# Forming the first Strassen-type weight combination of each feed-forward slab by accumulating DMA instead of a VectorE add

A Trainium2 kernel in Tile, reviewed for correctness before it was run.

## The reference

~~~python
import math
import jax, jax.numpy as jnp
from jax import lax
import numpy as np
D_MODEL = 2048
BATCH = 1
SEQ = 256
DEPTH = 2
N_A_LAYERS = DEPTH // 2
N_B_LAYERS = DEPTH - N_A_LAYERS
MEM_LEN = 256
MEM_HEADS = 4
MEM_HEAD_DIM = 128
MEM_WIDTH = MEM_HEADS * MEM_HEAD_DIM
MIX_WIDTH = D_MODEL
POOL_WIDTH = MIX_WIDTH - MEM_WIDTH
POOL_WINDOWS = (2, 4, 8, 16)
N_POOL_GROUPS = len(POOL_WINDOWS)
POOL_GROUP = POOL_WIDTH // N_POOL_GROUPS
DIFF_HEAD_DIM = 64
DIFF_V_DIM = 2 * DIFF_HEAD_DIM
DIFF_HEADS = POOL_WIDTH // DIFF_V_DIM
DIFF_QK_WIDTH = DIFF_HEADS * DIFF_HEAD_DIM
DIFF_V_WIDTH = DIFF_HEADS * DIFF_V_DIM
KV_WIDTH = 2 * DIFF_QK_WIDTH + DIFF_V_WIDTH
ROPE_THETA = 500000.0
ROPE_DIM = DIFF_HEAD_DIM // 4
D_FF = 4 * D_MODEL
Q_BLOCK = 128
EPS = 1e-6
NEG_INF = -1e30
kernel_name = 'yoco_pool_diffattn_memory_hybrid'
def rms_norm(x, g):
    xf = x.astype(jnp.float32)
    y = xf * lax.rsqrt(jnp.mean(xf * xf, axis=-1, keepdims=True) + EPS)
    return (y * g.astype(jnp.float32)).astype(x.dtype)
def rope_tables(seq):
    pos = jnp.arange(seq, dtype=jnp.float32)
    inv = ROPE_THETA ** (-(jnp.arange(ROPE_DIM // 2, dtype=jnp.float32) * 2.0) / ROPE_DIM)
    ang = pos[:, None] * inv[None, :]
    return jnp.cos(ang), jnp.sin(ang)
def partial_rope(t, cos, sin):
    half = ROPE_DIM // 2
    c = cos[None, :, None, :].astype(t.dtype)
    s = sin[None, :, None, :].astype(t.dtype)
    r1, r2, rest = t[..., :half], t[..., half:ROPE_DIM], t[..., ROPE_DIM:]
    return jnp.concatenate([r1 * c - r2 * s, r1 * s + r2 * c, rest], axis=-1)
def causal_multiscale_pool(u):
    B, S, _ = u.shape
    groups = u.astype(jnp.float32).reshape(B, S, N_POOL_GROUPS, POOL_GROUP)
    csum = jnp.cumsum(groups, axis=1)
    t = jnp.arange(S)
    outs = []
    for g, w in enumerate(POOL_WINDOWS):
        cg = csum[:, :, g]
        lag = jnp.pad(cg, ((0, 0), (w, 0), (0, 0)))[:, :S]
        count = jnp.minimum(t + 1, w).astype(jnp.float32)[None, :, None]
        outs.append((cg - lag) / count)
    mean = jnp.stack(outs, axis=2)
    return (mean - groups).astype(u.dtype)
def memory_cross_attention(q, mem, mem_norm_g, w_mem_kv, mq_g, mk_g):
    B, S, _ = q.shape
    M = mem.shape[1]
    mkv = rms_norm(mem, mem_norm_g) @ w_mem_kv
    k = mkv[..., :MEM_WIDTH].reshape(B, M, MEM_HEADS, MEM_HEAD_DIM)
    v = mkv[..., MEM_WIDTH:].reshape(B, M, MEM_HEADS, MEM_HEAD_DIM)
    q = rms_norm(q.reshape(B, S, MEM_HEADS, MEM_HEAD_DIM), mq_g)
    k = rms_norm(k, mk_g)
    s = jnp.einsum('bqhd,bkhd->bhqk', q, k).astype(jnp.float32) * (MEM_HEAD_DIM ** -0.5)
    p = jax.nn.softmax(s, axis=-1).astype(v.dtype)
    o = jnp.einsum('bhqk,bkhd->bqhd', p, v)
    return o.reshape(B, S, MEM_WIDTH)
def differential_attention(q1, q2, k1, k2, v, lam):
    B, S, H, dk = q1.shape
    dv = v.shape[-1]
    nb = S // Q_BLOCK
    scale = dk ** -0.5
    key_pos = jnp.arange(S)
    def blockify(t):
        return t.reshape(B, nb, Q_BLOCK, H, dk).transpose(1, 0, 2, 3, 4)
    def one_block(args):
        q1b, q2b, start = args
        q_pos = start + jnp.arange(Q_BLOCK)
        mask = key_pos[None, :] <= q_pos[:, None]
        def probs(qb, k):
            s = jnp.einsum('bqhd,bkhd->bhqk', qb, k).astype(jnp.float32) * scale
            return jax.nn.softmax(jnp.where(mask, s, NEG_INF), axis=-1)
        a = probs(q1b, k1) - lam * probs(q2b, k2)
        return jnp.einsum('bhqk,bkhd->bqhd', a.astype(v.dtype), v)
    starts = jnp.arange(nb) * Q_BLOCK
    out = lax.map(one_block, (blockify(q1), blockify(q2), starts))
    return out.transpose(1, 0, 2, 3, 4).reshape(B, S, H, dv)
def shared_kv(x, kv_norm, w_kv, k_norm, cos, sin):
    B, S, _ = x.shape
    kv = rms_norm(x, kv_norm) @ w_kv
    k1 = kv[..., :DIFF_QK_WIDTH].reshape(B, S, DIFF_HEADS, DIFF_HEAD_DIM)
    k2 = kv[..., DIFF_QK_WIDTH:2 * DIFF_QK_WIDTH].reshape(B, S, DIFF_HEADS, DIFF_HEAD_DIM)
    v = kv[..., 2 * DIFF_QK_WIDTH:].reshape(B, S, DIFF_HEADS, DIFF_V_DIM)
    k1 = partial_rope(rms_norm(k1, k_norm), cos, sin)
    k2 = partial_rope(rms_norm(k2, k_norm), cos, sin)
    return k1, k2, v
def squared_relu_mlp(h, w1, w2):
    z = jax.nn.relu(h @ w1)
    return (z * z) @ w2
def setup_inputs(seed: int = 0) -> dict:
    key = jax.random.key(seed)
    ks = jax.random.split(key, 20)
    f32 = jnp.float32
    def nrm(k, shape, scale):
        return jax.random.normal(k, shape, f32) * scale
    def gain(k, shape, noise=0.02):
        return 1.0 + noise * jax.random.normal(k, shape, f32)
    return {
        'x': nrm(ks[0], (BATCH, SEQ, D_MODEL), 1.0),
        'mem': nrm(ks[1], (BATCH, MEM_LEN, D_MODEL), 1.0),
        'mix_norm': gain(ks[2], (DEPTH, D_MODEL)),
        'w_in': nrm(ks[3], (DEPTH, D_MODEL, MIX_WIDTH), D_MODEL ** -0.5),
        'w_out': nrm(ks[4], (DEPTH, MIX_WIDTH, D_MODEL), 0.5 * MIX_WIDTH ** -0.5),
        'mem_norm': gain(ks[5], (DEPTH, D_MODEL)),
        'w_mem_kv': nrm(ks[6], (DEPTH, D_MODEL, 2 * MEM_WIDTH), D_MODEL ** -0.5),
        'mem_q_norm': gain(ks[7], (DEPTH, MEM_HEAD_DIM)),
        'mem_k_norm': gain(ks[8], (DEPTH, MEM_HEAD_DIM)),
        'ffn_norm': gain(ks[9], (DEPTH, D_MODEL)),
        'w_ff1': nrm(ks[10], (DEPTH, D_MODEL, D_FF), D_MODEL ** -0.5),
        'w_ff2': nrm(ks[11], (DEPTH, D_FF, D_MODEL), 0.5 * D_FF ** -0.5),
        'pool_w': nrm(ks[12], (N_A_LAYERS, N_POOL_GROUPS, POOL_GROUP, POOL_GROUP), POOL_GROUP ** -0.5),
        'pool_scale': gain(ks[13], (N_A_LAYERS, POOL_WIDTH), 0.1),
        'kv_norm': gain(ks[14], (D_MODEL,)),
        'w_kv': nrm(ks[15], (D_MODEL, KV_WIDTH), D_MODEL ** -0.5),
        'k_norm': gain(ks[16], (DIFF_HEAD_DIM,)),
        'q_norm': gain(ks[17], (N_B_LAYERS, DIFF_HEAD_DIM)),
        'diff_lambda': nrm(ks[18], (N_B_LAYERS, 4, DIFF_HEAD_DIM), 0.1),
        'subln_norm': gain(ks[19], (N_B_LAYERS, DIFF_V_DIM)),
    }
def reference(x, mem, mix_norm, w_in, w_out, mem_norm, w_mem_kv, mem_q_norm, mem_k_norm,
              ffn_norm, w_ff1, w_ff2, pool_w, pool_scale, kv_norm, w_kv, k_norm, q_norm,
              diff_lambda, subln_norm):
    B, S, _ = x.shape
    cos, sin = rope_tables(S)
    sk1 = sk2 = sv = None
    for i in range(DEPTH):
        if i == N_A_LAYERS:
            sk1, sk2, sv = shared_kv(x, kv_norm, w_kv, k_norm, cos, sin)
        u = rms_norm(x, mix_norm[i]) @ w_in[i]
        if i < N_A_LAYERS:
            a = i
            pooled = causal_multiscale_pool(u[..., :POOL_WIDTH])
            token_out = jnp.einsum('bsgc,gcd->bsgd', pooled, pool_w[a]).reshape(B, S, POOL_WIDTH) * pool_scale[a]
            mem_q = u[..., POOL_WIDTH:]
        else:
            b = i - N_A_LAYERS
            lam_init = 0.8 - 0.6 * math.exp(-0.3 * i)
            q1 = u[..., :DIFF_QK_WIDTH].reshape(B, S, DIFF_HEADS, DIFF_HEAD_DIM)
            q2 = u[..., DIFF_QK_WIDTH:2 * DIFF_QK_WIDTH].reshape(B, S, DIFF_HEADS, DIFF_HEAD_DIM)
            q1 = partial_rope(rms_norm(q1, q_norm[b]), cos, sin)
            q2 = partial_rope(rms_norm(q2, q_norm[b]), cos, sin)
            lq = diff_lambda[b].astype(jnp.float32)
            lam = jnp.exp(jnp.sum(lq[0] * lq[1])) - jnp.exp(jnp.sum(lq[2] * lq[3])) + lam_init
            o = differential_attention(q1, q2, sk1, sk2, sv, lam)
            token_out = (rms_norm(o, subln_norm[b]) * (1.0 - lam_init)).reshape(B, S, DIFF_V_WIDTH)
            mem_q = u[..., 2 * DIFF_QK_WIDTH:]
        mem_out = memory_cross_attention(mem_q, mem, mem_norm[i], w_mem_kv[i], mem_q_norm[i], mem_k_norm[i])
        x = x + jnp.concatenate([token_out, mem_out], axis=-1) @ w_out[i]
        x = x + squared_relu_mlp(rms_norm(x, ffn_norm[i]), w_ff1[i], w_ff2[i])
    return x
_drawn_inputs = setup_inputs
def setup_inputs(seed=0):
    import zlib
    import numpy as np
    out = dict(_drawn_inputs(seed))
    spreads = {}
    factors = {'mix_norm': 6.318,
     'mem_norm': 8.0,
     'mem_q_norm': 8.0,
     'mem_k_norm': 8.0,
     'ffn_norm': 3.539,
     'kv_norm': 8.0,
     'k_norm': 8.0,
     'q_norm': 8.0,
     'subln_norm': 8.0}
    for name, (base, spread) in spreads.items():
        noise = np.random.default_rng([zlib.crc32(name.encode()), seed]).standard_normal(out[name].shape)
        drawn = base * np.exp(spread * noise) if base else spread * noise
        out[name] = __import__('jax').numpy.asarray(drawn.astype(out[name].dtype))
    for name, factor in factors.items():
        out[name] = (out[name] * factor).astype(out[name].dtype)
    return out
~~~

## The kernel before

This version passed the check below.

Parts that the change does not touch are left out, as marked.

~~~python
import math
from contextlib import ExitStack
import numpy as np
import concourse.bass as bass
import concourse.tile as tile
from concourse import mybir
from concourse._compat import with_exitstack
F32 = mybir.dt.float32
F32R = mybir.dt.float32r
AF = mybir.ActivationFunctionType
ALU = mybir.AluOpType
AX = mybir.AxisListType
PSUM = bass.MemoryType.PSUM
P = 128
T = 256
NK = 16
HEADS = 12
EPS = 1e-6
LAM_INIT = 0.8 - 0.6 * math.exp(-0.3)
NH = 725
NBLK = 5796
SLOTS, AHEAD, LOADS, KOFF, RAWS = 6, 3, 3, 2, 4
CN = 0.5 ** (1.0 / 3.0)
LNC = math.log(CN)
G_MIX, G_MEM, G_FFN, G_KV = 0, 32, 64, 96
G_PS, G_MQ, G_MK, G_QN, G_KN, G_SUB = 112, 124, 126, 128, 129, 130
G_QR, G_KR = 131, 163
NPAR = 195
C_ID, C_MASK, C_COS, C_SIN, C_INV = 0, 128, 256, 288, 320
NCST = 336
NLAM = 256
WIN = (2, 4, 8, 16)
class Nothing:
    def _same(self, *a, **k):
        return self
    __call__ = __getattr__ = __getitem__ = __enter__ = _same
    __add__ = __radd__ = __sub__ = __rsub__ = __mul__ = __rmul__ = __floordiv__ = __neg__ = _same
    def __exit__(self, *a):
        return False
class Plan:
    def __init__(self):
        self.entries = []
        self.npos = 0
        self.jobs = []
        self.slabs = []
    def close(self):
        prep = []
        for job in self.jobs:
            late = job[0] == "S" and job[1] % 32 > 28
            if job[0] == "S" and job[2] == 0 and not late:
                prep.insert(max(0, len(prep) - KOFF), ("K", job[1]))
            if late and job[2] == 1:
                prep.append(("L", job[1]))
            prep.append(job)
        self.prep = prep
        self.where = {job: i for i, job in enumerate(prep)}
        self.loads = []
        self.need = {}
        for p in prep:
            if p[0] == "K":
                self.loads += [("S", p[1], 0), ("S", p[1], 1)]
            elif p[0] == "L":
                self.loads.append(("S", p[1], 1))
            elif p[0] == "S" and p[2] == 0 and ("S", p[1], 0) not in self.loads:
                self.loads.append(("S", p[1], 0))
            elif p[0] == "N" and p[1] % 2 == 0:
                self.loads.append(("N", p[1] // 2))
            self.need[p] = len(self.loads) - 1
        rows = sorted(self.loads, key=lambda r: r[0] == "N" and 8 * r[1] + 8 > self.npos)
        self.row = {r: h for h, r in enumerate(rows)}
        of = {}
        pos = 0
        for what in self.entries:
            of.setdefault(pos // 8, []).append(what)
            pos += what[4]
        self.order = []
        for r in rows:
            self.order += of[r[1]] if r[0] == "N" else self.slabs[r[1]][r[2]]
class Feed:
    def __init__(self, tc, wst, wpool, rows, plan, dry):
        self.tc, self.nc, self.wst, self.wpool, self.rows = tc, tc.nc, wst, wpool, rows
        self.plan, self.dry = plan, dry
        self.pos = 0
        self.slab_no = 0
        self.lp = self.pp = 0
        self.raw = {}
        self.split = {}
        self.t1 = None
        self.behind = None
        self.gate = None
        if not dry:
            self.hi = wpool.tile([P, SLOTS * 512], F32R, name="hi_ring")
            self.lo = wpool.tile([P, SLOTS * 512], F32R, name="lo_ring")
            self.busy = [False] * SLOTS
            self.at = 0
    def load(self, upto):
        while self.lp < min(upto, len(self.plan.loads)):
            r = self.plan.loads[self.lp]
            h = self.plan.row[r]
            n = 1024
            if r[0] == "N":
                n = min(1024, (self.plan.npos - 8 * r[1]) * P)
                t = self.wpool.tile([P, 1024], F32, tag="raw", bufs=RAWS, name=f"raw{h}")
            elif r[2] and r[1] % 32 > 29:
                t = self.spare[r[1] % 2]
            else:
                t = self.rows.tile([P, 1024], F32, tag="rows", bufs=3, name=f"slab{h}")
            self.nc.sync.dma_start(t[:, 0:n], self.wst[h, :, 0:n])
            self.raw[r] = t
            self.lp += 1
    def order(self, one, other):
        self.tc.add_manual_dep(
            one.ins, other,
            mybir.DependencyInfo(
                mybir.DependencyClass.NoSync, mybir.DependencyReason.SCHED_ONLY
            ),
        )
    def _slots(self, n):
        a = self.at if self.at + n <= SLOTS else 0
        if any(self.busy[a : a + n]):
            return None
        for i in range(a, a + n):
            self.busy[i] = True
        self.at = (a + n) % SLOTS
        return a
    def _split(self, job, src, n):
        a = self._slots(n)
        if a is None:
            return False
        hi, lo = self.hi[:, a * 512 : (a + n) * 512], self.lo[:, a * 512 : (a + n) * 512]
        self.last_cast = self.nc.scalar.copy(hi, src)
        low = self.nc.vector.tensor_sub(lo, src, hi.bitcast(F32))
        if self.behind:
            self.order(low, self.behind)
            self.behind = None
        self.split[job] = (hi, lo, range(a, a + n))
        return True
    def _prepare(self, p):
        sub, add = self.nc.vector.tensor_sub, self.nc.vector.tensor_add
        self.load(self.plan.need[p] + 1 + LOADS)
        if p[0] == "N":
            r = ("N", p[1] // 2)
            c = p[1] % 2 * 512
            if not self._split(p, self.raw[r][:, c : c + 512], 1):
                return False
            if c:
                del self.raw[r]
            return True
        ra, rb = self.raw[("S", p[1], 0)], self.raw.get(("S", p[1], 1))
        t1 = self.t1[1 if p[1] % 32 > 28 else p[1] % 2]
        def both():
            t2 = rb[:, 0:512].unsqueeze(1).to_broadcast([P, 2, 512])
            two = ra.rearrange("p (a c) -> p a c", a=2)
            sub(two, t2, two)
        if p[0] in "KL":
            one = add(t1, ra[:, 0:512], rb[:, 0:512])
            if self.gate:
                self.order(one, self.gate)
                self.gate = None
            sub(rb[:, 0:512], t1, rb[:, 512:1024])
            if p[0] == "L":
                both()
            return True
        src, n = ((ra, 2), (t1, 1), (rb, 2), (ra, 2))[p[2]]
        if not self._split(p, src, n):
            return False
        if p[2] == 0 and ("K", p[1]) in self.plan.need:
            both()
        if p[2] == 3:
            del self.raw[("S", p[1], 0)], self.raw[("S", p[1], 1)]
        return True
    def fill(self, job):
        i = self.plan.where[job]
        while self.pp < min(i + 1 + AHEAD, len(self.plan.prep)):
            if not self._prepare(self.plan.prep[self.pp]):
                assert self.pp > i
                break
            self.pp += 1
    def free(self, job):
        for i in self.split.pop(job)[2]:
            self.busy[i] = False
    def quad(self, what):
        job = ("N", self.pos // 4)
        if self.dry:
            self.plan.entries += what if isinstance(what, list) else [what]
            if self.pos % 4 == 0:
                self.plan.jobs.append(job)
            return Nothing(), Nothing()
        if self.pos % 4 == 0:
            self.fill(job)
        return self.split[job][:2]
    def block(self, what):
        hi, lo = self.quad(what)
        s = slice(self.pos % 4 * P, self.pos % 4 * P + P)
        return hi[:, s], lo[:, s]
    def used(self, n=1):
        self.pos += n
        if self.dry:
            self.plan.npos = self.pos
        elif self.pos % 4 == 0:
            self.free(("N", self.pos // 4 - 1))
    def slab(self, rows):
        if self.dry:
            self.plan.slabs.append(rows)
        self.slab_no += 1
        return self.slab_no - 1
    def job(self, n, j):
        job = ("S", n, j)
        if self.dry:
            self.plan.jobs.append(job)
            return Nothing(), Nothing()
        self.fill(job)
        return self.split[job][:2]
    def job_used(self, n, j):
        if not self.dry:
            self.free(("S", n, j))
@with_exitstack
def trunk(ctx: ExitStack, tc: tile.TileContext, *args):
    plan = Plan()
    none = Nothing()
    program(none, none, plan, True, *[none] * len(args))
    plan.close()
    program(ctx, tc, plan, False, *args)
    return plan.order
def program(ctx, tc, plan, dry, xT, memT, par, lam, cst, wst, yT):
    nc = tc.nc
    cp = ctx.enter_context(tc.tile_pool(name="cp", bufs=1))
    sp = ctx.enter_context(tc.tile_pool(name="sp", bufs=1))
    wp = ctx.enter_context(tc.tile_pool(name="wp", bufs=1))
    tp = ctx.enter_context(tc.tile_pool(name="tp", bufs=1))
    pp = ctx.enter_context(tc.tile_pool(name="pp", bufs=1, space=PSUM))
    nc.scalar.preload_act_table_set("natural_log_exp_and_others")
    feed = Feed(tc, wst, wp, tp, plan, dry)
    acc = {}
    pend = {}
    now = [0]
    def at(d, fn, rank=1):
        pend.setdefault(now[0] + d, []).append((rank, fn))
    def tick():
        now[0] += 1
        for _, fn in sorted(pend.pop(now[0], []), key=lambda x: x[0]):
            fn()
    def flush():
        while pend:
            tick()
    def vt(name):
        return tp.tile([P, T], F32, tag="v", bufs=6, name=name)
    def mmt(name):
        return pp.tile([P, 512], F32, tag="mm", bufs=3, name=name)
    def stt(out, a, s, b, op0, op1, **kw):
        return nc.vector.scalar_tensor_tensor(
            out=out, in0=a, scalar=s, in1=b, op0=op0, op1=op1, **kw
        )
    param = cp.tile([P, NPAR], F32, name="param")
    const = cp.tile([P, NCST], F32, name="const")
    memraw = sp.tile([P, NK, T], F32, tag="S1", name="memraw")
    resid = cp.tile([P, NK, T], F32, name="resid")
    nc.scalar.dma_start(param[:, G_MEM : G_MEM + NK], par[:, G_MEM : G_MEM + NK])
    def load_mem(k, n):
        nc.sync.dma_start(memraw[:, k : k + n, :], memT[:, k : k + n, :])
    def load_x(k, n):
        nc.sync.dma_start(resid[:, k : k + n, :], xT[:, k : k + n, :])
    if not dry:
        feed.load(1)
    load_mem(0, 1)
    load_mem(1, 1)
    if not dry:
        feed.load(2)
    load_mem(2, 2)
    if not dry:
        feed.load(3)
    load_mem(4, 4)
    nc.sync.dma_start(param[:, 0:G_MEM], par[:, 0:G_MEM])
    nc.sync.dma_start(param[:, G_MEM + NK :], par[:, G_MEM + NK :])
    if not dry:
        feed.load(4)
    ident = const[:, C_ID : C_ID + P]
    ones_d = cp.tile([P, P], F32, name="ones_d")
    ones_h = cp.tile([P, 2], F32, name="ones_h")
    eps = cp.tile([P, 1], F32, name="eps")
    lnc = cp.tile([P, 1], F32, name="lnc")
    nc.vector.memset(ones_d, 1.0 / 2048)
    nc.vector.memset(eps, EPS)
    nc.vector.memset(lnc, LNC)
    nc.gpsimd.memset(ones_h, 1.0 / 128)
    warm = pp.tile([P, P], F32, tag="st", bufs=1, name="warm")
    ones_c = nc.const_aps.tensor(1.0, (P, P), F32)
    for _ in range(10):
        nc.tensor.matmul(warm, ones_c, ones_c, start=True, stop=True)
    def gcol(c):
        return param[:, c : c + 1]
    def rsqrt(out, mean):
        l = vt("rs_l")
        nc.scalar.activation(l, mean, AF.Ln, bias=eps)
        h = vt("rs_h")
        nc.scalar.activation(h, l, AF.Exp, bias=lnc, scale=-0.5)
        t = vt("rs_t")
        nc.scalar.activation(t, h, AF.Square)
        t2 = vt("rs_t2")
        stt(t2, mean, EPS, t, ALU.add, ALU.mult)
        stt(out, t2, 3.0 * CN * CN, h, ALU.subtract, ALU.mult, reverse0=True)
    def rsqrt_cols(out, v, parts=None):
        n = v.shape[-1]
        w = [tp.tile([P, 16], F32, tag="w8", bufs=8, name="rc")[:, :n] for _ in range(4)]
        if parts:
            for t in range(2):
                x, s, b = parts(t)
                nc.scalar.activation(w[0][:, t : t + 1], x, AF.Ln, scale=s, bias=b)
        else:
            nc.scalar.activation(w[0], v, AF.Ln)
        nc.scalar.activation(w[1], w[0], AF.Exp, bias=lnc, scale=-0.5)
        nc.vector.tensor_mul(w[2], w[1], w[1])
        nc.vector.tensor_mul(w[3], w[2], v)
        stt(out, w[3], 3.0 * CN * CN, w[1], ALU.subtract, ALU.mult, reverse0=True)
    def stat(name):
        return pp.tile([P, T], F32, tag="st", bufs=1, name=name)
    def split_gain(dst, src, g):
        nc.scalar.activation(dst[:, 0:T], src, AF.Copy, scale=g)
        stt(dst[:, T : 2 * T], src, g, dst[:, 0:T].bitcast(F32), ALU.mult, ALU.subtract)
    def split_plain(dst, src):
        nc.scalar.copy(dst[:, 0:T], src)
        nc.vector.tensor_sub(dst[:, T : 2 * T], src, dst[:, 0:T].bitcast(F32))
    def a_part(ps, w, l, n, ks, xs, first=True, last=True, between=None):
        ks = list(ks)
        i = 0
        while i < len(ks):
            if between:
                between(i)
            two = []
            for k in ks[i : i + 2 - feed.pos % 2]:
                two.append((i, k % NK, *feed.block((w, l, k, n, 1))))
                feed.used()
                i += 1
            for c, k, hi, lo in two:
                nc.tensor.matmul(ps, hi, xs[:, k, :], start=first and c == 0, stop=False)
            for c, k, hi, lo in two:
                nc.tensor.matmul(
                    ps[:, T : 2 * T], lo, xs[:, k, 0:T], start=False,
                    stop=last and c == len(ks) - 1,
                )
            if feed.pos % 4 == 0:
                tick()
    def c_tile(ps, w, l, n, ks, xs):
        for i, k in enumerate(ks):
            hi, lo = feed.block((w, l, k, n, 1))
            k = k % NK
            nc.tensor.matmul(ps[:, 0:T], hi, xs[:, k, 0:T], start=i == 0, stop=False)
            nc.tensor.matmul(ps[:, 0:T], hi, xs[:, k, T : 2 * T], start=False, stop=False)
            nc.tensor.matmul(ps[:, 0:T], lo, xs[:, k, 0:T], start=False, stop=i == len(ks) - 1)
            feed.used()
            if feed.pos % 4 == 0:
                tick()
    def wide_step(ps, what, xs, k):
        hi, lo = feed.quad(what)
        x = [(xs[:, k, t * P : t * P + P], xs[:, k, T + t * P : T + t * P + P]) for t in range(2)]
        if what[:2] == ("w_mem_kv", 0) and k < 2:
            for t in range(2):
                nc.tensor.matmul(ps[t], x[t][0], hi, start=k == 0, stop=False)
            for t in range(2):
                nc.tensor.matmul(ps[t], x[t][1], hi, start=False, stop=False)
            for t in range(2):
                nc.tensor.matmul(ps[t], x[t][0], lo, start=False, stop=False)
        else:
            for t in range(2):
                nc.tensor.matmul(ps[t], x[t][1], hi, start=k == 0, stop=False)
# ... lines 366 to 375 left out
    def by_head(row, d):
        return row if d == P else row.rearrange("p (h m d) -> p m h d", m=2, d=d)
    def by_map(row, d):
        return row if d == P else row.rearrange("p (m h d) -> p m h d", m=2, d=d)
    def rstd_from(name):
        st = stat("st_" + name)
        nc.tensor.matmul(st, ones_d, acc[name], start=True, stop=True)
        r = cp.tile([P, T], F32, tag="r_" + name, name="r_" + name)
        rsqrt(r, st)
        return r
    def columns(name):
# ... lines 387 to 392 left out
        v = tp.tile([P, 2], F32, tag="m2", bufs=12, name="cv")
        nc.vector.tensor_scalar_add(v, st[:, 0:4].rearrange("p (a b) -> p a b", b=2)[:, :, 0], EPS)
        col = cp.tile([P, 2], F32, tag="c_" + name, name="c_" + name)
        rsqrt_cols(col, v)
        col2 = cp.tile([P, 2], F32, tag="d_" + name, name="d_" + name)
        nc.vector.tensor_mul(col2, col, col)
        return col, col2
    def key_rows(ps, cols, d):
        n = 512 // d
        raw = tp.tile([P, 2, 512], F32, tag="rows", bufs=3, name="krow")
        v = tp.tile([P, 2, n], F32, tag="w16", bufs=6, name="kv")
        for t in range(2):
# ... lines 405 to 407 left out
            sq = tp.tile([P, 512], F32, tag="rowsq", bufs=1, name="ksq")
            nc.scalar.activation(sq, raw[:, t, :], AF.Square)
            nc.vector.tensor_reduce(
                out=v[:, t, :], in_=sq.rearrange("p (h d) -> p h d", d=d), axis=AX.X, op=ALU.add
            )
        v = v.rearrange("p t n -> p (t n)")
        nc.vector.tensor_scalar(out=v, in0=v, scalar1=1.0 / d, scalar2=EPS, op0=ALU.mult, op1=ALU.add)
        y = tp.tile([P, 2 * n], F32, tag="w16", bufs=6, name="ky")
        rsqrt_cols(y, v)
# ... lines 417 to 421 left out
    def query_rows(ps, cols, d):
        raw = tp.tile([P, 2, 512], F32, tag="rows", bufs=3, name="qrow")
        n = 512 // d
        v = tp.tile([P, 2 * n], F32, tag="w16", bufs=6, name="qv")
        for t in range(2):
            nc.scalar.copy(by_head(raw[:, t, :], d), by_map(ps[t], d))
            sq = tp.tile([P, 512], F32, tag="rowsq", bufs=1, name="qsq")
            nc.scalar.activation(sq, raw[:, t, :], AF.Square, scale=d ** -0.5)
            nc.vector.tensor_reduce(
                out=v[:, n * t : n * t + n], in_=sq.rearrange("p (h d) -> p h d", d=d),
                axis=AX.X, op=ALU.add,
            )
            nc.vector.tensor_scalar(
                out=v[:, n * t : n * t + n], in0=v[:, n * t : n * t + n],
                scalar1=cols[1][:, t : t + 1], scalar2=EPS, op0=ALU.mult, op1=ALU.add,
            )
        return raw, v
    def query_scale(v, cols):
        n = v.shape[-1] // 2
        y = tp.tile([P, 2 * n], F32, tag="y16", bufs=3, name="qy")
# ... lines 442 to 447 left out
    def rope(raw, tabs):
        for t in range(2):
            rows = raw[:, t, :].rearrange("p (h d) -> p h d", d=64)
            c, s = (x[:, 16 * t : 16 * t + 16].unsqueeze(1) for x in tabs)
            a = tp.tile([P, 8, 16], F32, tag="rope_a", bufs=2, name="ra")
            b = tp.tile([P, 8, 16], F32, tag="rope_b", bufs=2, name="rb")
# ... lines 454 to 461 left out
    def rope_tables(g, name):
        tabs = []
        for i, c in enumerate((C_COS, C_SIN)):
            t = cp.tile([P, 32], F32, name=f"{name}{i}")
# ... lines 466 to 472 left out
    def turn_rows(raw, i, dst, g, low=None):
        t4 = pp.tile([P, 2, T], F32, tag="ot"[i // 2 % 2], bufs=1, name="tr")
# ... lines 475 to 485 left out
    def mem_query(src, gq, cols):
        q = vt("mq")
        sq = vt("mq_sq")
        ql = tp.tile([P, T], F32R, tag="acc", bufs=1, name="mq_lo")
# ... lines 490 to 493 left out
        y = tp.tile([P, 2], F32, tag="m2", bufs=12, name="mq_y")
        def stats():
# ... lines 496 to 501 left out
            v2 = tp.tile([P, 2], F32, tag="m2", bufs=12, name="mq_v")
# ... lines 503 to 508 left out
    def mem_head(q, y, k, v, e, pT, out, lag, pv_lag=6, tag="s"):
        def product(out, a, b, first, last):
            nc.tensor.matmul(out, a[0], b[0], start=first, stop=False)
            nc.tensor.matmul(out, a[0], b[1], start=False, stop=False)
            nc.tensor.matmul(out, a[1], b[0], start=False, stop=last)
        def scores():
            s = pp.tile([P, 2, T], F32, tag=tag, bufs={"s": 2, "mm": 3}[tag], name="ms")
            for t in range(2):
                product(s[:, t, :], [x[:, t * P : t * P + P] for x in q], k, True, True)
            m = tp.tile([P, 2], F32, tag="m2", bufs=12, name="mm_max")
            nc.vector.tensor_reduce(out=m, in_=s, axis=AX.X, op=ALU.max, negate=True)
            nc.vector.tensor_mul(m, m, y)
            z = tp.tile([P, 2], F32, tag="m2", bufs=12, name="mm_sum")
# ... lines 522 to 526 left out
            zr = tp.tile([P, 2], F32, tag="m2", bufs=12, name="mm_rec")
# ... lines 528 to 530 left out
        def turn():
            t4 = pp.tile([P, 2, T], F32, tag="t", bufs=1, name="mt")
# ... lines 533 to 539 left out
        def pv():
            o = pp.tile([P, T], F32, tag="o", bufs=1, name="mo")
# ... lines 542 to 548 left out
    def mem_gain(l):
        g = cp.tile([P, 1], F32, tag=f"mqg{l}", name=f"mqg{l}")
        nc.vector.tensor_scalar_mul(g, gcol(G_MQ + l), 128.0 ** -0.5)
        return g
    def add_square(key, src, first, act=False):
        if first:
            acc[key] = tp.tile([P, T], F32, tag="acc", bufs=1, name="acc")
            nc.gpsimd.tensor_mul(acc[key], src, src)
            return
        sq = vt("psq")
        if act:
            nc.scalar.activation(sq, src, AF.Square)
        else:
            nc.gpsimd.tensor_mul(sq, src, src)
        nc.gpsimd.tensor_add(acc[key], acc[key], sq)
    def later_square(n):
        if n == 0:
            acc["x"] = tp.tile([P, T], F32, tag="acc", bufs=1, name="acc")
# ... lines 567 to 579 left out
    def ffn(l, xs, tags, done):
        z = sp.tile([P, NK, 512], F32R, tag=tags[0], name=f"z{l}")
        sit = sp.tile([P, 8, 1024], F32R, tag=tags[1], name=f"sit{l}")
        room = sp.tile([P, 6144], F32, tag="big", name=f"room{l}")
        stage = [room[:, T * j : T * j + T] for j in range(8)]
        sums = [room[:, 2048 + 512 * j : 2560 + 512 * j] for j in range(2)]
        feed.spare = [room[:, 1024 * j : 1024 * j + 1024] for j in range(2)]
        feed.t1 = [room[:, 3072 + 512 * j : 3584 + 512 * j] for j in range(2)]
        outs = [room[:, 4096 + 512 * j : 4608 + 512 * j] for j in range(3)]
        r = []
# ... lines 590 to 620 left out
        def up_tile(q, i, ps):
# ... lines 622 to 624 left out
            y = evict(ps)
            def first():
                nc.vector.tensor_add(y[:, 0:T], y[:, 0:T], y[:, T : 2 * T])
                stt(y[:, 0:T], y[:, 0:T], 0.0, r[0], ALU.max, ALU.mult)
            at(1, first)
            at(3, lambda: nc.scalar.activation(stage[i % 8], y[:, 0:T], AF.Square))
            if q == 0 or i > 0:
                convert(i, 3)
        def down_tile(q, n, ps, between=None):
# ... lines 634 to 640 left out
            x = evict(ps)
            def add():
                nc.vector.tensor_add(resid[:, n, :], resid[:, n, :], x[:, 0:T])
                nc.vector.tensor_add(resid[:, n, :], resid[:, n, :], x[:, T : 2 * T])
                if q == 3:
                    done(n)
            at(1, add)
        def bank():
            return pp.tile([P, 512], F32, tag="st", bufs=1, name="x_bank")
        def product(p, q, i, a, hi, lo):
            ps = banks[p]
            first, last = q == 0 and i == 0, q == 3 and i == 7
            nc.tensor.matmul(ps, a[1], hi, start=first, stop=False)
            nc.tensor.matmul(ps, a[0], hi, start=False, stop=False)
            nc.tensor.matmul(ps, a[0], lo, start=False, stop=last)
# ... lines 656 to 680 left out
        def open_banks():
            tags = (("mm", 3), ("mm", 3), ("mm", 3), ("s", 2), ("s", 2), ("o", 1), ("t", 1))
            for p, (tag, bufs) in enumerate(tags):
                banks.append(pp.tile([P, 512], F32, tag=tag, bufs=bufs, name=f"p{p}"))
        def finish_banks():
            p1, p2, p5, p6, p3, p7, p4 = banks
            low = tp.tile([P, 2, 512], F32, tag="rows", bufs=3, name="c_a")
            upp = tp.tile([P, 2, 512], F32, tag="rows", bufs=3, name="c_b")
            c11, c12 = upp[:, 0, :], upp[:, 1, :]
            u, v = low[:, 0, :], low[:, 1, :]
            add, sub = nc.vector.tensor_add, nc.vector.tensor_sub
            nc.scalar.copy(u, p1)
            nc.scalar.copy(v, p5)
            add(c11, u, p2)
            add(u, u, p6)
            sub(c12, v, u)
            add(u, u, p7)
            add(c12, c12, p3)
            sub(v, v, u)
            sub(u, u, p4)
            def turn(h):
                c = 8 + 2 * h
                t4 = pp.tile([P, 2, T], F32, tag="ot"[h % 2], bufs=1, name="ct")
# ... lines 704 to 723 left out
        for q in range(3):
            tiles = [("f", 0)] + [("d", n) for n in range(8)] + [("f", i) for i in range(1, NK)]
            for t, (kind, i) in enumerate(tiles):
# ... lines 727 to 730 left out
                if kind == "f":
                    up_tile(q + 1, i, bank())
                else:
                    down_tile(q, i, bank())
                if kind == "d" and i == 7:
# ... lines 736 to 739 left out
        def last(q=3):
# ... lines 741 to 749 left out
            def between(n):
                return lambda b: some(ends[n][b // 4]) if b > 0 and b % 4 == 0 else None
            for n in range(8):
                if n < 6:
                    some(ends[n][0])
                if n == 5:
                    finish_banks()
                ps = bank() if n < 6 else mmt("ff2")
                down_tile(q, n, ps, between(n) if n < 6 else None)
        return last
    big = sp.tile([P, 6144], F32, tag="big", name="big0")
# ... lines 761 to 770 left out
    mems = sp.tile([P, NK, 512], F32R, tag="S0", name="mems0")
    xs = sp.tile([P, NK, 512], F32R, tag="S2", name="xs0")
# ... lines 773 to 776 left out
    def two_squares(key, src, k):
        two = src[:, k : k + 2, :].rearrange("p a t -> p (a t)")
        if k == 0:
            acc[key] = tp.tile([P, 2 * T], F32, tag="acc2", bufs=1, name="acc2")
            one = nc.scalar.activation(acc[key], two, AF.Square)
            if key == "mem" and not dry:
                feed.order(one, feed.last_cast.ins.name)
            return
        sq = tp.tile([P, 512], F32, tag="rowsq", bufs=1, name="sq2")
        nc.scalar.activation(sq, two, AF.Square)
        nc.vector.tensor_add(acc[key], acc[key], sq)
        if k == NK - 2:
            both, acc[key] = acc[key], tp.tile([P, T], F32, tag="acc", bufs=1, name="acc")
            nc.vector.tensor_add(acc[key], both[:, 0:T], both[:, T : 2 * T])
    nc.vector.tensor_scalar_mul(mems[:, 0, 0:T], memraw[:, 0, :], gcol(G_MEM))
    one = stt(
        mems[:, 0, T : 2 * T], memraw[:, 0, :], gcol(G_MEM), mems[:, 0, 0:T].bitcast(F32),
        ALU.mult, ALU.subtract,
    )
    if not dry:
        feed.behind = one.ins.name
    kps = [mmt("mk0") for _ in range(2)]
    vps = [pp.tile([P, 512], F32, tag="s", bufs=2, name="mv0") for _ in range(2)]
    mem_c = []
    for k in range(NK):
# ... lines 802 to 807 left out
        if k == 11:
            nc.sync.dma_start(const, cst)
        if k % 2 == 0 and k >= 2:
            two_squares("mem", memraw, k - 2)
# ... lines 812 to 816 left out
    pooled = sp.tile([P, NK, 512], F32R, tag="S1", name="pooled")
# ... lines 818 to 820 left out
    cat = sp.tile([P, NK, 512], F32R, tag="S0", name="cat0")
# ... lines 822 to 828 left out
    mv = tp.tile([P, 2, 512], F32R, tag="rows", bufs=3, name="mv0")
    for t in range(2):
        split_rows(mv[:, t, :], mv_lo[:, t, :], vps[t], mem_c[0][:, t : t + 1])
    lamt = vt("lamt")
    nc.sync.dma_start(lamt, lam)
    lp = lamt.rearrange("p (a d) -> p a d", a=4)
    ld = tp.tile([P, 2], F32, tag="m2", bufs=12, name="ld")
    for i in range(2):
        lt = vt("lt")
        nc.vector.tensor_mul(lt[:, 0:64], lp[:, 2 * i, :], lp[:, 2 * i + 1, :])
        nc.vector.tensor_reduce(out=ld[:, i : i + 1], in_=lt[:, 0:64], axis=AX.X, op=ALU.add)
    le = tp.tile([P, 2], F32, tag="m2", bufs=12, name="le")
    nc.scalar.activation(le, ld, AF.Exp)
    nlam = cp.tile([P, 1], F32, name="nlam")
# ... lines 843 to 846 left out
    ps = [mmt("mq0"), pp.tile([P, 512], F32, tag="o", bufs=1, name="mq0")]
# ... lines 848 to 858 left out
    mq0 = tp.tile([P, 4, T], F32R, tag="rows", bufs=3, name="mq0")
# ... lines 860 to 898 left out
    def group_w(g):
        for n in range(3):
            tag, bufs = ("s", 2) if n < 2 else ("o", 1)
            ps = pp.tile([P, 512], F32, tag=tag, bufs=bufs, name="pw")
            for i in range(3):
# ... lines 904 to 912 left out
    def out_tiles(l, cat, lead, ks, fx, between, later):
        def tile_bank(n):
            if n in (3, 4):
                return pp.tile([P, 512], F32, tag="s", bufs=2, name="wo")
            return mmt("wo")
        def close(ps, n):
# ... lines 919 to 921 left out
            resid_done(n, [(fx, G_FFN + 16 * l)])
        first = []
        for tiles, parts in lead:
            for part in parts:
                for n in tiles:
                    opens = n == len(first)
                    if opens:
                        first.append(tile_bank(n))
                    a_part(first[n], "w_out", l, n, part, cat, first=opens, last=False)
        between()
        every = [k for tiles, parts in lead if 0 in tiles for part in parts for k in part]
        for n in range(NK):
            if n < len(first):
                ps = first[n]
                a_part(ps, "w_out", l, n, ks, cat, first=False)
            else:
                ps = tile_bank(n)
                a_part(ps, "w_out", l, n, every + ks, cat)
            if n < len(later) and later[n]:
                at(later[n], lambda ps=ps, n=n: close(ps, n))
            else:
                close(ps, n)
    group_u(3)
# ... lines 945 to 953 left out
    fx = sp.tile([P, NK, 512], F32R, tag="S2", name="fx0")
# ... lines 955 to 958 left out
    x_kv = sp.tile([P, NK, 512], F32R, tag="S2", name="x_kv")
# ... lines 960 to 963 left out
    x_mx = sp.tile([P, NK, 512], F32R, tag="S0", name="x_mx")
    for n in range(NK):
        at(14 + 2 * n, lambda n=n: split_gain(x_mx[:, n, :], resid[:, n, :], gcol(G_MIX + 16 + n)))
    kv = sp.tile([P, 6144], F32, tag="big", name="big1")
    kT = kv[:, 0:3072].rearrange("p (c t) -> p c t", c=12)
    vv = kv[:, 3072:6144].rearrange("p (a d) -> p a d", a=2)
    mems1 = sp.tile([P, NK, 512], F32R, tag="S1", name="mems1")
    def mem_again(p):
        t = wp.tile([P, 4, T], F32, tag="raw", bufs=4, name="memraw1")
        nc.sync.dma_start(t, memT[:, 4 * p : 4 * p + 4, :])
        for k in range(4):
            at(
# ... lines 976 to 982 left out
    qcol = cp.tile([P, 1], F32, name="qcol")
    nc.vector.tensor_scalar_mul(qcol, gcol(G_QN), 0.125)
    def pair_of_banks(c, name):
        if c % 2:
            return [pp.tile([P, 512], F32, tag="s", bufs=2, name=name) for _ in range(2)]
# ... lines 988 to 1009 left out
    att = sp.tile([P, 8192], F32, tag="S2", name="att")
# ... lines 1011 to 1016 left out
    cat1 = sp.tile([P, NK, 512], F32R, tag="S1", name="cat1")
    mk1_lo = cat1[:, 12:16, 0:T]
    mv1_lo = cat1[:, 12:16, T : 2 * T].rearrange("p h (a d) -> p h a d", a=2)
    mv1 = tp.tile([P, 2, 512], F32R, tag="rows", bufs=3, name="mv1")
    mk1 = tp.tile([P, 4, T], F32R, tag="rows", bufs=3, name="mk1")
# ... lines 1022 to 1049 left out
    gsub = cp.tile([P, 1], F32, name="gsub")
    nc.vector.tensor_scalar_mul(gsub, gcol(G_SUB), 1.0 - LAM_INIT)
    def diff_head(h, q, y, lag, turn_lag, pv_lag, back_lag):
        e1, e0, a, aT = e1b[h % 2], e0b[h % 2], ab[h % 2], aTb[h % 2]
        yh = y.rearrange("p (t h m) -> p t h m", t=2, m=2)[:, :, h % 4, :]
        ez = tp.tile([P, 2], F32, tag="ez", bufs=6, name="ez")
        def scores():
            s = [pp.tile([P, 3, P], F32, tag="s", bufs=2, name=f"s{m}") for m in range(2)]
# ... lines 1058 to 1064 left out
            mx3 = tp.tile([P, 2, 3], F32, tag="m6", bufs=4, name="mx3")
# ... lines 1066 to 1073 left out
            mx = tp.tile([P, 2, 2], F32, tag="m4", bufs=6, name="mx")
            nc.vector.tensor_mul(mx, mx3[:, :, 0:2].rearrange("p m t -> p t m"), yh)
            z = tp.tile([P, 2, 2], F32, tag="m4", bufs=6, name="z")
# ... lines 1077 to 1082 left out
            zr = tp.tile([P, 2], F32, tag="m2", bufs=12, name="zr")
# ... lines 1084 to 1086 left out
            for t, e, dst in ((1, e1, a[:, P : P + T]), (0, e0, a[:, 0:P])):
                stt(dst, e[:, 1, :], zr[:, t : t + 1], e[:, 0, :], ALU.mult, ALU.add)
        def turn():
            t3 = pp.tile([P, 384], F32, tag="t", bufs=1, name="dt")
# ... lines 1091 to 1093 left out
        def pv():
            o = pp.tile([P, 2, P], F32, tag="o", bufs=1, name="do")
# ... lines 1096 to 1103 left out
            ss = tp.tile([P, 2], F32, tag="m2", bufs=12, name="o_ss")
# ... lines 1105 to 1109 left out
            v = tp.tile([P, 2], F32, tag="m2", bufs=12, name="o_v")
            stt(v, ss, 1.0 / P, ez, ALU.mult, ALU.add)
            yo = tp.tile([P, 2], F32, tag="m2", bufs=12, name="o_y")
            rsqrt_cols(yo, v, lambda t: (ss[:, t : t + 1], 1.0 / P, ez[:, t : t + 1]))
            for t in range(2):
                nc.vector.tensor_scalar_mul(osb[:, t, :], o[:, t, :], yo[:, t : t + 1])
            def back():
                f = pp.tile([P, T], F32, tag="st", bufs=1, name="o_t")
# ... lines 1118 to 1122 left out
        at(lag + turn_lag, turn, 2)
        at(lag + pv_lag, pv, 0 if h < 9 else 2)
    for c in range(3):
        ps = pair_of_banks(0, "q1")
# ... lines 1127 to 1130 left out
        for i in range(2):
# ... lines 1132 to 1134 left out
            for g in range(2):
                h = 2 * i + g
                diff_head(
                    2 * j + g, q[:, g, :], y, 6 + 4 * h, 6 if h == 3 and c < 2 else 4,
                    *((8, 6 if h == 1 else 4), (8, 5 if h == 3 else 6), (8, 5))[c],
                )
    pT1 = tp.tile([P, 2, T], F32R, tag="acc2", bufs=1, name="pT1")
    pT1_lo = tp.tile([P, 2, T], F32R, tag="rowsq", bufs=1, name="pT1_lo")
    for h in range(4):
        ps = mmt("mq1")
        x = ps[:, 0:T]
        if h < 3:
# ... lines 1147 to 1149 left out
            nc.vector.tensor_add(x, ps[:, 0:T], x)
        else:
            c_tile(ps, "w_in", 1, 12 + h, range(NK), x_mx)
        q, y = mem_query(x, mqg1, c1)
        mem_head(
            q, y, (mk1[:, h, :], mk1_lo[:, h, :]),
            lambda mb, h=h: (mv1[:, mb, h * P : h * P + P], mv1_lo[:, h, mb, :]),
            em1[h % 2], (pT1, pT1_lo), cat1[:, 12 + h, :], 4, 8, "mm" if h < 3 else "s",
        )
    fx1 = sp.tile([P, NK, 512], F32R, tag="S0", name="fx1")
    parts = [list(range(8)), [12, 8]]
    lead1 = [(range(3), parts), (range(3, 5), [parts[0] + parts[1]]), (range(5), [[13, 9], [14, 10]])]
    out_tiles(1, cat1, lead1, [15, 11], fx1, flush, (0, 1, 3, 7, 10))
    down = ffn(1, fx1, ("S2", "S1"), lambda n: nc.sync.dma_start(yT[:, n, :], resid[:, n, :]))
    down()
    flush()
# ... lines 1166 to 1197 left out
def kernel(**inputs):
# ... lines 1199 to 1211 left out
    args = [
        nc.dram_tensor(n, v.shape, mybir.dt.from_np(v.dtype), kind="ExternalInput").ap()
        for n, v in arrays.items()
    ]
    args.append(nc.dram_tensor("in_w", (NH, P, 1024), F32, kind="ExternalInput").ap())
    args.append(nc.dram_tensor("out_y", (P, NK, T), F32, kind="ExternalOutput").ap())
# ... lines 1218 to 1237 left out
~~~

## The change

Each slab of the second feed-forward matrix needs the sum T1 of the first halves of its two weight rows, which VectorE used to compute into `t1`. The new version loads the first half of row 0 straight into the `t1` buffer. It then has a GpSimd DMA add the first half of row 1 on top with `accum_op=ALU.add`. Row 1 is otherwise loaded only in its second half, and the "K" and "L" steps keep one subtraction, so VectorE loses a 512-column pass per slab.

~~~diff
--- before.py
+++ after.py
@@ -104,11 +104,22 @@
             elif r[2] and r[1] % 32 > 29:
                 t = self.spare[r[1] % 2]
             else:
                 t = self.rows.tile([P, 1024], F32, tag="rows", bufs=3, name=f"slab{h}")
-            self.nc.sync.dma_start(t[:, 0:n], self.wst[h, :, 0:n])
+            if r[0] == "N":
+                self.nc.sync.dma_start(t[:, 0:n], self.wst[h, :, 0:n])
+            elif r[2] == 0:
+                self.nc.sync.dma_start(t, self.wst[h])
+                self.nc.sync.dma_start(self.first(r[1]), self.wst[h, :, 0:512])
+            else:
+                self.nc.gpsimd.dma_start(
+                    self.first(r[1]), self.wst[h, :, 0:512], accum_op=ALU.add
+                )
+                self.nc.sync.dma_start(t[:, 512:1024], self.wst[h, :, 512:1024])
             self.raw[r] = t
             self.lp += 1
+    def first(self, n):
+        return self.t1[1 if n % 32 > 28 else n % 2]
     def order(self, one, other):
         self.tc.add_manual_dep(
             one.ins, other,
             mybir.DependencyInfo(
@@ -146,19 +157,18 @@
             if c:
                 del self.raw[r]
             return True
         ra, rb = self.raw[("S", p[1], 0)], self.raw.get(("S", p[1], 1))
-        t1 = self.t1[1 if p[1] % 32 > 28 else p[1] % 2]
+        t1 = self.first(p[1])
         def both():
             t2 = rb[:, 0:512].unsqueeze(1).to_broadcast([P, 2, 512])
             two = ra.rearrange("p (a c) -> p a c", a=2)
             sub(two, t2, two)
         if p[0] in "KL":
-            one = add(t1, ra[:, 0:512], rb[:, 0:512])
+            one = sub(rb[:, 0:512], t1, rb[:, 512:1024])
             if self.gate:
                 self.order(one, self.gate)
                 self.gate = None
-            sub(rb[:, 0:512], t1, rb[:, 512:1024])
             if p[0] == "L":
                 both()
             return True
         src, n = ((ra, 2), (t1, 1), (rb, 2), (ra, 2))[p[2]]
~~~

## The check

The check is the build for the chip, then a run in the instruction-level simulator with its race detector on. The run must end, and the outputs must be finite and agree with the reference within bounds. The ways it can end:

A. it passes
B. a data race: two accesses to the same memory (SBUF, PSUM or DRAM) that nothing orders, a PSUM bank conflict among them
C. a semaphore race: a wait that different increments can meet, or an increment or clear that is not ordered with a wait and can change what the wait sees
D. deadlock or hang: instructions wait on each other for ever, whether the build finds the cycle, the simulator stops, or the run times out
E. NaN or inf turns up in an output or on the way
F. wrong values: finite, but they differ from the reference by more than the check allows
G. a read of memory that was never written or still holds another tile's data, or an access out of bounds
H. the build refuses the kernel: no space, an operand or instruction that the hardware rules do not allow, or a check of the builder such as low-precision accumulation
I. the chip stops the program with an error

## The review, before the run

**Lifetime of `t1` (highest risk).** Before, `t1` was written in the K or L step, just ahead of its readers. Now it is written in `load()`, which `_prepare` calls first with `self.plan.need[p] + 1 + LOADS`, so up to three loads beyond the needed one. Tile orders conflicting accesses as the code issues them. A slab's row-0 load issued before an earlier slab's `t1` readers therefore replaces their data, with proper semaphores and no race report. The readers are `sub(rb[:, 0:512], t1, rb[:, 512:1024])` and the split of job 1.

- Slabs 0 to 28 of a layer use `t1[n % 2]`. Slab n+2 reuses the buffer, and loads (n+1,0), (n+1,1), (n+2,0) lie between. One N load after job (n,1) keeps (n+2,0) outside the window of three. In quarters 0 to 2 the N tiles supply many. In the last quarter the margin looks positive.

- Slabs 29, 30 and 31 all use `t1[1]`, from `1 if n % 32 > 28 else n % 2`. That was sound when L n filled `t1` and S n 1 consumed it next in `prep`. Now slab 30's row-0 load writes the same buffer. When L 29 is prepared, `need` is the index of load (29,1), and three further loads are issued before the `sub`. Load (30,0) stays out only if at least three N loads lie between job (29,1) and job (30,0), so about five or six quads. The same must hold between 30 and 31.

- Supply: the last four slabs must finish before `finish_banks()` at n == 5. Five down tiles of 16 blocks give 20 quads, or 10 N loads, about 2.5 per slab. Two gaps of three would leave four for everything else. The lines that fill `ends` are not shown, but no even spread reaches three.

- Consequence: L 29 reads a `t1` holding slab 30's first half, with or without slab 30's addend. T1 and T2 are then wrong, and so are T3 and T4 through `both()`. Banks p5, p6, p7 and p4 take finite wrong products, which reach output tiles 8 to 15 in both layers.

**Order of copy and accumulate.** Sync writes `first(n)`, then GpSimd accumulates onto the same bytes. Tile sees two writes to one region and makes the second wait for the first's completion. The Trainium skill's page "DMA: Bandwidth & Descriptors" allows accumulation only on the GpSimd path, which is the one used. Source and destination are both F32.

**Row buffers.** `rb[:, 0:512]` is no longer loaded. The K/L `sub` writes it before `both()` and job 2 read it, so there is no uninitialised read. The `spare` rows follow the same pattern.

**`t1` being None.** `feed.t1` is set on entry to `ffn`. The first slab load comes during the up tiles of quarter 0, so `first()` finds a buffer. The dry pass never calls `load`.

**Algebra.** The sum is the same fp32 addition, and `rb[:, 0:512]` had no other consumer.

**Deadlock.** The new `t1` copy sits on the in-order sync queue and waits for accesses issued earlier. A cycle would need (31,0) issued before L 29, meaning no N load across nearly two slabs, which is unlikely. GpSimd's other work is only delayed.

**Gate.** `self.order(one, self.gate)` now binds the `sub`, which is still the first VectorE instruction of K.

**PSUM and semaphores.** No bank use changes, and Tile makes every wait.

Least trust: `first()` for n % 32 > 28, combined with `LOADS` = 3.

A 11%, B 4%, C 1%, D 6%, E 1%, F 71%, G 2%, H 3%, I 1%.

Forecast: F.

## The result

The version gave wrong values.

~~~text
output 0 (1, 256, 2048): relative error 2.227e-01 (under 2e-2 is asked for); farthest at (0, 232, 1655): 0.26030516624450684 for -17.994915008544922
~~~

## Why

**The fault.** A write to the `t1` buffer moved from the step just before its readers to the prefetch, but the buffer kept its old sharing rule. The lines responsible are these two:

`self.nc.sync.dma_start(self.first(r[1]), self.wst[h, :, 0:512])`

`return self.t1[1 if n % 32 > 28 else n % 2]`

Slabs 29, 30 and 31 of each layer all map to `t1[1]`. In the version before, step L of a late slab filled `t1` and job 1 of the same slab followed in `prep`, so one buffer was enough.

**Order of events.**
- `_prepare` starts with `self.load(self.plan.need[p] + 1 + LOADS)`. With `LOADS` = 3, it issues three loads beyond the one that the step needs.
- At L 29 the needed load is (29,1). The load (30,0) stays outside the window only if three or more N loads stand between them.
- An N load covers two quads, so three of them need at least five quads.
- In `last`, the slots come from `b % 4 == 0`, which puts one quad between neighbouring slots. `finish_banks()` runs at `n == 5`, so about 20 quads (10 N loads) serve the last four slabs. That is about 2.5 N loads per slab.
- With an even spread, (30,0) is therefore issued first in code order and overwrites `t1[1]`. Only then does `sub(rb[:, 0:512], t1, rb[:, 512:1024])` of L 29 read it.
- The same three N loads are needed between slabs 30 and 31.

Tile orders conflicting accesses as the code issues them. The stale read is therefore properly synchronised, and the result is finite and wrong.

**Where it shows.** A wrong T1 spoils job 1, the first half of `rb` in job 2 and, through `both()`, both halves of `ra` in job 3. That is four of the seven products. The banks are turned into tiles from `c = 8 + 2 * h` on. If feature columns are laid out as tile times 128, the worst column 1655 is 12·128 + 119, in tile 12, inside that range. A relative error of 2.227e-01 is plausible for one or a few bad slabs out of 32, though no run separates them.

**Repair (none shown; not run).** One returns the late slabs to the old path:
- In `load`, for a slab row with `r[1] % 32 > 28`, load the whole row into `t` for both rows and do not touch `first(n)`.
- In `_prepare`, for "L" only, put back `add(t1, ra[:, 0:512], rb[:, 0:512])` before the `sub`.

For the late slabs `t1[1]` is then written again immediately before its readers, which removes this cause. The removed add for "K" has nothing to do with the late slabs; the lines that set `gate` are not printed.

**Not settled.** The lines that fill `ends` are left out, so the exact overlap is an estimate. Slabs up to 28 alternate two buffers and need at least one N load between job 1 of slab n and load (n+2,0), and no run shows that margin. No run isolates the accumulating DMA itself, so its correctness in the simulator is not separately shown.

## On a chip

It would do harm on a chip as well: the instructions in code order overwrite the sum before it is read, and semaphores that keep that order faithfully would deliver the same wrong products. This rests on the kernel's code and on the estimated spacing of the late slabs; nothing was run on a chip.

## The review in hindsight

The forecast was F and the result was F. The deciding step was to ask when `t1` is written rather than by which instruction: "Now it is written in `load()`", up to three loads ahead. The review then checked the buffer rule for the slabs that do not alternate.

The count of N loads, "about 2.5 per slab" against the three required, turned a suspicion into a likely fault. The review also explained why no race would be reported and why a deadlock was unlikely. The worst element is consistent with the review's "output tiles 8 to 15".

One statement stayed weaker than the rest: for slabs up to 28 the margin "looks positive". The result neither confirms nor refutes it. The count for the late slabs rested on an even spread, because the lines that fill `ends` are not printed, and the review said so.

## What to carry to other kernels

When a computed value becomes something the prefetch writes, its buffer lives from the earliest possible load to the last reader, so count again how many buffers that needs. Take the lookahead in loads and compare it with the fewest loads that can stand between the last reader and the next writer of the same buffer, especially at tails where a special index rule applies. Automatic dependencies keep conflicting accesses in code order; they do not notice that code order itself overwrites a value too soon, and the result can be finite wrong numbers.
